# A change to a kernel

A Trainium2 kernel in raw Bass. Each change is traced through the code before it is run; then its result is given, and at the end why.

## The inputs

From the reference program:

~~~python
D_MODEL = 1024
BATCH = 1
SEQ = 256
DEPTH = 1
CHUNK = 64
Q_BLOCK = 128
POOL_WINDOWS = (2, 4, 8, 16)
N_POOL_GROUPS = len(POOL_WINDOWS)
POOL_WIDTH = D_MODEL // 2
POOL_GROUP = POOL_WIDTH // N_POOL_GROUPS
N_HEADS = 4
HEAD_DIM = D_MODEL // 16
V_HEAD_DIM = 2 * HEAD_DIM
QK_WIDTH = N_HEADS * 2 * HEAD_DIM
ATTN_WIDTH = N_HEADS * V_HEAD_DIM
ROT_DIM = HEAD_DIM // 4
ROPE_THETA = 500000.0
N_BRANCHES = 2
IN_WIDTH = POOL_WIDTH + 2 * QK_WIDTH + ATTN_WIDTH + N_BRANCHES * D_MODEL
N_EXPERTS = 32
TOP_K = 4
D_EXPERT = D_MODEL
SWIGLU_LIMIT = 7.0
SWIGLU_ALPHA = 1.702
NORM_EPS = 1e-6
kernel_name = "hybrid_pool_diffattn_moe_block"
_drawn_inputs = setup_inputs
def setup_inputs(seed: int = 0) -> dict:
    key = jax.random.key(seed)
    ks = jax.random.split(key, 26)
    f32 = jnp.float32
    nrm = lambda k, shape, sc: jax.random.normal(k, shape, f32) * sc
    L, D, E, F = DEPTH, D_MODEL, N_EXPERTS, D_EXPERT
    return {
        "x": nrm(ks[0], (BATCH, SEQ, D), 1.0),
        "mix_norm_g": 1.0 + nrm(ks[1], (L, D), 0.05),
        "w_in": nrm(ks[2], (L, D, IN_WIDTH), D ** -0.5),
        "b_branch_gate": nrm(ks[3], (L, N_BRANCHES * D), 0.02),
        "pool_w": nrm(ks[4], (L, N_POOL_GROUPS, POOL_GROUP, POOL_GROUP), POOL_GROUP ** -0.5),
        "pool_scale": 1.0 + nrm(ks[5], (L, POOL_WIDTH), 0.1),
        "pool_up": nrm(ks[6], (L, POOL_WIDTH, D), POOL_WIDTH ** -0.5),
        "q_norm_g": 1.0 + nrm(ks[7], (L, HEAD_DIM), 0.05),
        "k_norm_g": 1.0 + nrm(ks[8], (L, HEAD_DIM), 0.05),
        "lambda_q1": nrm(ks[9], (L, HEAD_DIM), 0.1),
        "lambda_k1": nrm(ks[10], (L, HEAD_DIM), 0.1),
        "lambda_q2": nrm(ks[11], (L, HEAD_DIM), 0.1),
        "lambda_k2": nrm(ks[12], (L, HEAD_DIM), 0.1),
        "subln_g": 1.0 + nrm(ks[13], (L, V_HEAD_DIM), 0.05),
        "attn_up": nrm(ks[14], (L, ATTN_WIDTH, D), ATTN_WIDTH ** -0.5),
        "w_out": nrm(ks[15], (L, D, D), D ** -0.5),
        "ffn_norm_g": 1.0 + nrm(ks[16], (L, D), 0.05),
        "router_w": nrm(ks[17], (L, D, E), D ** -0.5),
        "router_b": nrm(ks[18], (L, E), 0.01),
        "exp_w_gate": nrm(ks[19], (L, E, D, F), D ** -0.5),
        "exp_b_gate": nrm(ks[20], (L, E, F), 0.02),
        "exp_w_up": nrm(ks[21], (L, E, D, F), D ** -0.5),
        "exp_b_up": nrm(ks[22], (L, E, F), 0.02),
        "exp_w_down": nrm(ks[23], (L, E, F, D), F ** -0.5),
        "exp_b_down": nrm(ks[24], (L, E, D), 0.02),
    }
def setup_inputs(seed=0):
    import zlib
    import numpy as np
    out = dict(_drawn_inputs(seed))
    spreads = {}
    factors = {'b_branch_gate': 3.16,
     'lambda_k1': 5.419,
     'exp_b_gate': 7.054,
     'exp_b_up': 8.0,
     'exp_b_down': 6.691}
    for name, (base, spread) in spreads.items():
        noise = np.random.default_rng([zlib.crc32(name.encode()), seed]).standard_normal(out[name].shape)
        drawn = base * np.exp(spread * noise) if base else spread * noise
        out[name] = __import__('jax').numpy.asarray(drawn.astype(out[name].dtype))
    for name, factor in factors.items():
        out[name] = (out[name] * factor).astype(out[name].dtype)
    return out
~~~

## The kernel

This version passes the check below. Parts that the changes do not touch are left out, as marked.

~~~python
from contextlib import ExitStack
import numpy as np
import concourse.bass as bass
from concourse import mybir
ALU = mybir.AluOpType
ACT = mybir.ActivationFunctionType
AX = mybir.AxisListType
F32 = mybir.dt.float32
F32R = mybir.dt.float32r
BF16 = mybir.dt.bfloat16
I32 = mybir.dt.int32
P = 128
D = 1024
S = 256
NT = S // P
NC = D // P
# ... lines 17 to 23 left out
E = 32
TOPK = 4
# ... lines 26 to 28 left out
LAM_INIT = 0.8 - 0.6
MASKED = -1e30
NEVER = 3e38
HALF = 512
SLOTS = 8
PIECE = NC * HALF
# ... lines 35 to 41 stand in the diff
HOLD = 2 * PIECE
ARENA = HOLD + 10896
C_IDENT, C_TRI, C_ONES, C_IOTA, C_INV, C_COS, C_SIN, C_MINUS, C_WIDTH = 0, 128, 256, 384, 448, 512, 528, 544, 545
R_MIXG, R_BGATE, R_PSCALE, R_SUBLN, R_FFNG, R_ROWS = 0, 32, 48, 52, 53, 61
def shape_constants():
    c = np.zeros((P, C_WIDTH), np.float32)
# ... lines 48 to 55 left out
    ang = np.arange(S, dtype=np.float32)[:, None] * inv[None, :]
# ... lines 57 to 60 left out
def build(nc, A, consts, out):
    with ExitStack() as ctx:
        def sb(name, shape, dt=F32):
            return ctx.enter_context(nc.sbuf_tensor(name, shape, dt))
        def sem(name):
            return ctx.enter_context(nc.semaphore(name))
        ps = ctx.enter_context(nc.psum_tensor("ps", [P, 8, HALF], F32))
# ... lines 68 to 73 left out
        small = sb("small", [P, 256])
# ... lines 75 to 77 left out
        ident = con[:, C_IDENT:C_IDENT + P]
# ... lines 79 to 121 left out
        xt = part(NT * D).rearrange("p (t d) -> p t d", t=NT)
        qk_tok = xt.rearrange("p t (w c) -> p w t c", w=2)
        rw = part(NC * E).rearrange("p (c e) -> p c e", c=NC)
        rb = part(E)
        four_rows = part(E)
        part_logit = part(S)
# ... lines 128 to 132 left out
        m_split = pair(places["gate"], places["gate"] + NC * S, NC)
# ... lines 134 to 142 left out
        junk2 = h_in_flat
        assert taken[0] == places["q"]
        x2T = part(NC * S).rearrange("p (c s) -> p c s", c=NC)
        taken[0] = places["q"]
        h_got = part(HALF)
        act_flat = part(HALF)
        actT = part(NC * BLOCK).rearrange("p (c h s) -> p c h s", c=4, h=2)
        y_e = part(HALF)
        left, expo, logit, combf, ranks = [act_flat[:, NT * E * i:NT * E * (i + 1)].rearrange("p (t e) -> p t e", t=NT)
                                           for i in range(5)]
        act_out = act_flat
# ... lines 154 to 162 left out
        next_e = rounded(places["expert"], P).rearrange("p (h s) -> p h s", h=2)
# ... lines 164 to 174 left out
        top = sb("top", [P, NT, 8])
        four = sb("four", [P, NT, 8])
# ... lines 177 to 182 left out
        ss = small[:, 0:2]
        rstd = small[:, 2:4]
        qss = small[:, 8:40].rearrange("p (i g) -> p i g", i=4)
        qrs = small[:, 40:72].rearrange("p (i g) -> p i g", i=4)
        lam2 = small[:, 136:138]
        neglam = small[:, 138:139]
        mx = small[:, 140:144].rearrange("p (b m) -> p b m", b=2)
        den = small[:, 200:216].rearrange("p (u m) -> p u m", m=2)
        rden = small[:, 216:224]
        ratio = small[:, 224:232]
        oeps = small[:, 232:240]
        phalf = small[:, 240:244]
        var = small[:, 244:246]
        qeps = small[:, 246:248]
        oss = small[:, 152:160]
        ors = small[:, 160:168]
        hgate = small[:, 168:184]
        subln8 = small[:, 184:185]
# ... lines 201 to 206 stand in the diff
                  + [(lamv[:, i, :], A[n][0:1, :].broadcast_to([P, HD]))
                     for i, n in enumerate(("lambda_q1", "lambda_q2", "lambda_k1", "lambda_k2"))]
                  + [(poolw, A["pool_w"][0].rearrange("g c d -> c g d")),
                     (rw, A["router_w"][0].rearrange("(c p) e -> p c e", p=P)),
                     (rb, A["router_b"][0:1, :].broadcast_to([P, E]))])
        rows = [(R_MIXG, A["mix_norm_g"].rearrange("l (c p) -> (l c) p", p=P)),
# ... lines 213 to 279 left out
        wo_done = sem("wo_done")
        x2_ready = sem("x2_ready")
        x2_sq = sem("x2_sq")
        x2_var = sem("x2_var")
        x2_std = sem("x2_std")
        x2_root = sem("x2_root")
# ... lines 286 to 291 stand in the diff
        x2T_even = sem("x2T_even")
        x2T_odd = sem("x2T_odd")
        x2T_last = sem("x2T_last")
        part_done = sem("part_done")
        part_moved = sem("part_moved")
        counts_ready = sem("counts_ready")
        four_ready = sem("four_ready")
# ... lines 299 to 304 left out
        pick_ready = sem("pick_ready")
# ... lines 306 to 310 left out
        act_ready = sem("act_ready")
# ... lines 312 to 314 left out
        hg_ready = sem("hg_ready")
        h_turned = sem("h_turned")
        act_T = sem("act_T")
# ... lines 318 to 330 left out
        def cut(w, half):
            return w[:, :, HALF * half:HALF * (half + 1)]
        front = ([w_in[:, :, 512 + 512 * i:1024 + 512 * i] for i in range(3)] + [w_in[:, :, 0:512]]
                 + [w_in[:, :, 2048 + 512 * i:2560 + 512 * i] for i in range(2)]
                 + [whole(A["pool_up"][0])]
                 + [w_in[:, :, 3072 + 512 * i:3584 + 512 * i] for i in range(2)]
                 + [whole(A["attn_up"][0])] + [cut(w_out, 0), cut(w_out, 1)])
# ... lines 338 to 345 stand in the diff
            return LAND + SPLIT.index(n) % HIS
        GB1, WO1 = GB_P + 1, WO_P + 1
        ORDER = [GB1 % LAND, H_SLOT, AUP_P % LAND, hi_slot(AUP_P), WO_P % LAND, hi_slot(WO_P), WO1 % LAND, hi_slot(WO1)]
        LEFT_BY = [None, GB1, AUP_P, WO_P, WO1]
        assert sorted(ORDER) == list(range(SLOTS))
        seat = [ORDER.index(k) for k in range(SLOTS)]
# ... lines 352 to 357 left out
        def split_slot(n, wide=False):
            return tuple(as_chunks(ap, wide) for ap in split_piece(n))
        def hold(k):
            if k == 0:
                return hold_front.rearrange("p (h x) -> p h x", h=2)
            return ring[:, 2 * (k - 1):2 * k, :]
        def hold_chunks(k):
            return hold(k).rearrange("p h (c n) -> p h c n", c=4)
        def landings(k):
# ... lines 367 to 376 stand in the diff
            if n < PAIR:
                return divmod(n, MATRICES)
            return ((E - 2, 0), (E - 2, 1), (E - 1, 0), (E - 1, 1), (E - 2, 2), (E - 1, 2))[n - PAIR]
        h_split = tuple(ring_r[seat[H_SLOT]][:, NC * S * i:NC * S * (i + 1)].rearrange("p (c s) -> p c s", c=NC)
                        for i in range(2))
        PARTS = 4
        def lo_count(n, q):
            return PARTS * SPLIT.index(n) + q + 1
# ... lines 385 to 401 left out
        def front_piece_free(eng, n):
# ... lines 403 to 407 left out
            else:
                eng.wait_ge(wo_done, wo_count(1, n - WO_P))
        @block.sync
        def _(sp):
            def load_matrix(r, base, n):
# ... lines 413 to 425 left out
                expert = base + in_pass
                name = ("exp_w_gate", "exp_w_up", "exp_w_down")[m]
                if not halved(n):
                    src = A[name][0].rearrange("e (p r) n -> p e (r n)", p=P)[:, bass.ds(expert, 1), :]
                    sp.dma_start(hold(k).rearrange("p h x -> p (h x)"),
                                 src.rearrange("p e x -> p (e x)")).then_inc(matrix_in[k], 16)
                    return
                by_half = "e (h p c) n -> p e h c n" if m == 2 else "e (p h c) n -> p e h c n"
                src = A[name][0].rearrange(by_half, p=P, h=2)[:, bass.ds(expert, 1)].rearrange("p e h c n -> p h (e c n)")
                sp.dma_start(hold(k)[:, 0, :], src[:, 0, :]).then_inc(matrix_in[k], 16)
                if halved(n) and not at_start:
                    sp.wait_ge(piece_done, of_round + both_halves)
                if n not in TAIL:
                    sp.dma_start(hold(k)[:, 1, :], src[:, 1, :]).then_inc(lower_in[k], 16)
                    return
                for signal, (c0, c1) in zip(tail_before if n == DOWN30 else tail_last, TAIL[n]):
                    sp.dma_start(hold(k)[:, 1, D * c0:D * c1], src[:, 1, D * c0:D * c1]).then_inc(signal, 16)
# ... lines 443 to 450 left out
            sp.dma_start(xt[:, 0, :], A["x"][0, 0:P, :]).then_inc(x_in[0], 16)
            r0, src = rows[0]
            sp.dma_start(prow[r0:r0 + src.shape[0], :], src).then_inc(mix_in, 16)
            sp.dma_start(xt[:, 1, :], A["x"][0, P:S, :]).then_inc(x_in[1], 16)
# ... lines 455 to 457 left out
            for n, src in enumerate(front):
# ... lines 459 to 465 left out
                sp.dma_start(front_slot(n, wide=src.shape[1] == 4), src).then_inc(slot_in[n % LAND], 16)
                if n == PUP_P + LAND:
                    for k, name in enumerate(("exp_b_gate", "exp_b_up", "exp_b_down")):
                        for row in range(4):
                            half = row // 2
                            sp.dma_start(bias_raw[E * row:E * (row + 1), k, :],
                                         A[name][0][:, HALF * half:HALF * (half + 1)]).then_inc(bias_in, 16)
                if n == GB_P + 1:
                    sp.wait_ge(qk_T, 4)
                    for t in range(NT):
                        sp.dma_start(xt[:, t, :], A["x"][0, P * t:P * (t + 1), :]).then_inc(x_again, 16)
# ... lines 477 to 495 left out
        def _(pe):
            mm, tr = nc.tensor.matmul, nc.tensor.transpose
            ALL = slice(None)
            def piece_wait(n):
                pe.wait_ge(slot_in[n % LAND], 16 * (n // LAND + 1))
            def split_wait(n, q):
                pe.wait_ge(w_hi, PARTS * SPLIT.index(n) + q + 1)
                pe.wait_ge(w_lo, lo_count(n, q))
            def mm3(dst, a, b, start, stop):
                mm(dst, a[0], b[1], start=start, stop=False)
                mm(dst, a[1], b[0], start=False, stop=False)
                return mm(dst, a[0], b[0], start=False, stop=stop)
            def both(ops, *at):
                return tuple(ap[at] for ap in ops)
# ... lines 510 to 518 left out
            tr(ps[:, 6, 0:NC], prow[0:NC, :], ident[0:NC, 0:NC]).then_inc(cols_T, 1)
# ... lines 520 to 526 left out
            def spread_norm():
                pe.wait_ge(rows_in, 16 * 4)
                tr(ps[:, 1, R_BGATE:R_ROWS], prow[R_BGATE:R_ROWS, :],
                   ident[R_BGATE:R_ROWS, R_BGATE:R_ROWS]).then_inc(cols_T, 1)
# ... lines 531 to 571 left out
            def by_channel(s, piece, cc):
                strip_start(s)
                columns = slice(P * cc, P * (cc + 1))
# ... lines 575 to 657 left out
            for t in range(NT):
                pe.wait_ge(o_normed, t + 1)
                for h in range(HEADS):
                    last = tr(ps[:, 2 + t, P * h:P * (h + 1)], otok[:, t, VD * h:VD * (h + 1)], ident)
# ... lines 662 to 667 left out
            def early_logits():
                pe.wait_ge(rw_ready, 1)
                pe.wait_ge(x2T_even, 2)
                for c in range(4):
                    last = mm(ps[E * c:E * (c + 1), 4, 0:S], rw[:, c, :], x2T[:, c, :], start=True, stop=True)
                last.then_inc(part_done, 1)
            def project(t, half):
                for m in range(NC):
                    if t == 0 and half == 0:
                        pe.wait_ge(m_hi, m + 1)
# ... lines 678 to 699 stand in the diff
                    mm(ps[:, bank, :], bias_rows[:, 0, 0:P], bias_rows[:, 1, :], start=True, stop=True)
            def start_from_residual(t, half):
                mm(ps[:, 2 * t + half, :], ident, xt[:, t, HALF * half:HALF * (half + 1)], start=True, stop=True)
            project(0, 0)
            project(1, 0)
# ... lines 705 to 723 stand in the diff
            mm(ps[:, 5, 0:E], tri, chosen[:, 0, :], start=True, stop=True)
            mm(ps[:, 5, E:2 * E], ones, chosen[:, 0, :], start=True, stop=False)
            mm(ps[:, 5, E:2 * E], tri, chosen[:, 1, :], start=False, stop=True).then_inc(rank_done, 1)
# ... lines 727 to 733 stand in the diff
                    for half in range(2):
                        last = mm(ps[BLOCK * half:BLOCK * (half + 1), 6, :], pick[:, t, :],
                                  h2[:, t, HALF * half:HALF * (half + 1)], start=(t == 0), stop=(t == NT - 1))
                last.then_inc(gathered, 1)
            def turn(bank, src):
                for c in range(4):
                    last = tr(ps[:, bank, P * c:P * (c + 1)], src[:, P * c:P * (c + 1)], ident)
                return last
            def scatter(y, weights, signal=None):
                for t in range(NT):
                    for half in range(2):
                        rows = slice(BLOCK * half, BLOCK * (half + 1))
                        last = mm(ps[:, 2 * t + half, :], weights[rows, P * t:P * (t + 1)], y[rows, :],
# ... lines 747 to 755 stand in the diff
                    elif halved(n) and n not in TAIL:
                        pe.wait_ge(lower_in[at], r * (16 * lowers(at, MATRICES * E)) + step * (16 * lowers(at, PASS))
                                   + 16 * lowers(at, n + 1))
                    for c in range(4):
                        if half == 1 and n in TAIL:
                            for landed, (c0, _c1) in zip(tail_before if n == DOWN30 else tail_last, TAIL[n]):
                                if c == c0:
                                    pe.wait_ge(landed, r * 16 + 16)
                        for to in range(2):
                            last = mm(ps[BLOCK * to:BLOCK * (to + 1), bank, :], src[:, c, half, :],
                                      hold_chunks(at)[:, half, c, HALF * to:HALF * (to + 1)],
                                      start=False, stop=(half == 1 and c == 3), skip_group_check=True)
                    last.then_inc(piece_done, 1)
            def biases(k, bank, named):
                mm(ps[:, bank, :], named.rearrange("p h s -> p (h s)"), bias_rows[:, k, :],
                   start=True, stop=False, skip_group_check=True)
            def turn_weights(bank):
                for t in range(NT):
                    last = tr(ps[:, bank, P * t:P * (t + 1)], pickw[:, t].rearrange("p h s -> p (h s)"), ident)
                last.then_inc(pick_T, 1)
            def gate_and_up(r, step, n, i):
# ... lines 777 to 782 left out
                biases(1, 5, next_e)
                product(r, step, n + 1, 5, h_in)
            def turns(i):
                pe.wait_ge(pick_ready, i + 2)
                gather()
                pe.wait_ge(act_ready, i + 1)
                turn(7, act_out).then_inc(act_T, 1)
                turn_weights(5)
                pe.wait_ge(hg_ready, i + 2)
                turn(6, h_got).then_inc(h_turned, 1)
            def expert(r, step, j):
                i = r * E + step * UNROLL + j
                gate_and_up(r, step, MATRICES * j, i)
                turns(i)
                pe.wait_ge(actT_ready, i + 1)
                biases(2, 7, this_e)
# ... lines 799 to 806 stand in the diff
                pe.wait_ge(pickT_ready, i + 2)
                biases(1, 5, next_e)
# ... lines 809 to 818 stand in the diff
                pe.wait_ge(actT_ready, i + 2)
                product(r, 0, DOWN31, 4, last_actT)
            def experts(r):
# ... lines 822 to 835 stand in the diff
            with pe.If(rounds > 1):
                with pe.Fori(1, rounds) as r:
                    pe.wait_ge(pickT_ready, r * E + 1)
                    pe.wait_ge(y_ready, r * E + 1)
                    scatter(last_y, last_pickT)
                    pe.wait_ge(pick_ready, r * E + 1)
                    gather()
                    pe.wait_ge(hg_ready, r * E + 1)
                    turn(6, h_got).then_inc(h_turned, 1)
# ... lines 845 to 849 left out
        def _(act):
            fn = nc.scalar.activation
            act.dma_start(con[:], consts).then_inc(con_in, 16)
            for r0, src in rows[1:]:
                act.dma_start(prow[r0:r0 + src.shape[0], :], src).then_inc(rows_in, 16)
# ... lines 855 to 857 left out
            for t in range(NT):
                act.wait_ge(x_in[t], 16)
                fn(junk[:, t, :], xt[:, t, :], ACT.Square, accum_out=ss[:, t:t + 1]).then_inc(x_sq, 1)
                act.wait_ge(x_var, t + 1)
                fn(rstd[:, t:t + 1], var[:, t:t + 1], ACT.Sqrt).then_inc(x_std, 1)
            def hi_part(n, q):
# ... lines 864 to 869 left out
                nc.scalar.copy(quarter(hi, q), quarter(ring[:, seat[n % LAND], :], q)).then_inc(w_hi, 1)
# ... lines 871 to 873 left out
            for t in range(NT):
                for q in range(2):
                    act.wait_ge(normed_T, 2 * t + q + 1)
                    place = (slice(None), slice(4 * q, 4 * q + 4), slice(P * t, P * (t + 1)))
                    nc.scalar.copy(h_split[0][place], h_normed[place]).then_inc(h_hi, 1)
            hi_parts(K_P)
            for i in range(4):
# ... lines 881 to 892 left out
                fn(qrs[:, i, :], qrs[:, i, :], ACT.Sqrt).then_inc(qk_std, 1)
# ... lines 894 to 901 left out
            fn(lam2, lam2, ACT.Exp).then_inc(lam_exp, 1)
# ... lines 903 to 929 left out
            def head_squares(t):
# ... lines 931 to 933 left out
                fn(junk[:, t, 0:HALF], ps[:, 3, :], ACT.Square).then_inc(o_ready, 1)
            for step in range(STEPS_ATT):
                b = step % 2
                if step < len(units):
# ... lines 938 to 940 left out
                    for m in range(2):
                        fn(prob[:, b, m, 0:keys], ps[:, 4 + 2 * b + m, 0:keys], ACT.Exp, bias=mx[:, b, m:m + 1],
                           accum_out=den[:, step, m:m + 1]).then_inc(exp_ready, 1)
# ... lines 944 to 946 left out
                if 1 <= step <= len(units):
                    t, h = units[step - 1]
                    act.wait_ge(diff_T, step)
                    nc.scalar.copy(diffT[:, (step - 1) % 2, 0:P * (t + 1)], ps[:, 2, 0:P * (t + 1)]).then_inc(diffT_ready, 1)
# ... lines 951 to 957 left out
            fn(ors, ors, ACT.Sqrt).then_inc(o_std, 1)
# ... lines 959 to 962 left out
            for t in range(NT):
                act.wait_ge(o_T, t + 1)
                fn(o_split[0][:, :, P * t:P * (t + 1)], ps[:, 2 + t, :].rearrange("p (h s) -> p h s", h=HEADS), ACT.Copy,
                   scale=subln8).then_inc(o_hi, 1)
            hi_parts(WO_P)
            for c in range(NC + 4, 2 * NC):
                gate_tanh(c)
            hi_parts(WO_P + 1)
            for m in range(NC):
                act.wait_ge(merged, m + 1)
                nc.scalar.copy(m_split[0][:, m, :], gate[:, NC + m, :]).then_inc(m_hi, 1)
            act.wait_ge(bias_in, 16 * 12)
            nc.scalar.copy(bias_first, bias_raw).then_inc(bias_hi, 1)
            def squares2(t, half):
                act.wait_ge(x2_ready, wo_count(t, half))
                if wo_count(t, half) > 1:
                    act.wait_ge(x2_sq, wo_count(t, half) - 1)
# ... lines 980 to 986 stand in the diff
                for half in range(2):
# ... lines 988 to 1002 stand in the diff
            normed(0)
            act.wait_ge(top_ready, 1)
            for t in range(NT):
                fn(expo[:, t, :], logit[:, t, :], ACT.Exp, bias=negtop[:, t:t + 1]).then_inc(top_exp, 1)
            act.wait_ge(gathered, 1)
            nc.scalar.copy(h_got, ps[:, 6, :]).then_inc(hg_ready, 1)
            act.wait_ge(rounds_ready, 1)
            rounds = act.value_load(rounds_i[0:1, 0:1], min_val=1, max_val=ROUNDS)
            def expert(r, step, j):
                base = step * UNROLL
                done = r * E + base
                act.wait_ge(g_ready, done + (j + 1))
                fn(sig, g1, ACT.Sigmoid, scale=ALPHA).then_inc(sig_ready, 1)
                act.wait_ge(gathered, done + (j + 2))
                nc.scalar.copy(h_got, ps[:, 6, :]).then_inc(hg_ready, 1)
                act.wait_ge(act_T, done + (j + 1))
                nc.scalar.copy(actT.rearrange("p c h s -> p (c h s)"), ps[:, 7, :]).then_inc(actT_ready, 1)
                act.wait_ge(pick_T, done + (j + 1))
                nc.scalar.copy(pickT, ps[:, 5, 0:S]).then_inc(pickT_ready, 1)
                act.wait_ge(piece_done, done * PIECES_PER_EXPERT + (PIECES_PER_EXPERT * j + 6))
                nc.scalar.copy(y_e, ps[:, 7, :]).then_inc(y_ready, 1)
            def last_pair(r):
# ... lines 1025 to 1027 left out
                fn(sig, g1, ACT.Sigmoid, scale=ALPHA).then_inc(sig_ready, 1)
                act.wait_ge(gathered, i + 2)
                nc.scalar.copy(h_got, ps[:, 6, :]).then_inc(hg_ready, 1)
                act.wait_ge(act_T, i + 1)
                nc.scalar.copy(actT.rearrange("p c h s -> p (c h s)"), ps[:, 7, :]).then_inc(actT_ready, 1)
                act.wait_ge(pick_T, i + 1)
                nc.scalar.copy(pickT, ps[:, 5, 0:S]).then_inc(pickT_ready, 1)
                act.wait_ge(g_ready, i + 2)
                fn(sig, g1, ACT.Sigmoid, scale=ALPHA).then_inc(sig_ready, 1)
                act.wait_ge(act_T, i + 2)
                nc.scalar.copy(last_actT.rearrange("p c h s -> p (c h s)"), ps[:, 6, :]).then_inc(actT_ready, 1)
                act.wait_ge(pick_T, i + 2)
                nc.scalar.copy(last_pickT, ps[:, 5, 0:S]).then_inc(pickT_ready, 1)
                act.wait_ge(piece_done, pieces + 2 * (DOWN30 + 1))
                nc.scalar.copy(y_e, ps[:, 7, :]).then_inc(y_ready, 1)
                act.wait_ge(piece_done, pieces + 2 * (DOWN31 + 1))
                nc.scalar.copy(last_y, ps[:, 4, :]).then_inc(y_ready, 1)
            def experts(r):
# ... lines 1046 to 1051 stand in the diff
                with act.Fori(1, rounds) as r:
                    act.wait_ge(gathered, r * E + 1)
                    nc.scalar.copy(h_got, ps[:, 6, :]).then_inc(hg_ready, 1)
                    experts(r)
            for t in range(NT):
                act.wait_ge(scattered, 2 * t + 1)
                nc.scalar.copy(y_out[:, t, 0:HALF], ps[:, 2 * t, :]).then_inc(act_out_ready, 1)
            act.wait_ge(act_out_ready, NT)
            act.dma_start(out[0, P:S, 0:HALF], y_out[:, 1, 0:HALF]).then_inc(out_done, 16)
        @block.gpsimd
        def _(pool):
            steps = [0]
            def own(ins):
                steps[0] += 1
                ins.then_inc(pool_step, 1)
                pool.wait_ge(pool_step, steps[0])
            gp = nc.gpsimd
            own(gp.memset(uT[:, :, 0:PAD], 0.0))
# ... lines 1070 to 1073 left out
            gp.memset(four[:], NEVER).then_inc(four_ready, 1)
            pool.wait_ge(four_ready, 1)
# ... lines 1076 to 1094 left out
            pool.wait_ge(logit_done, 1)
# ... lines 1096 to 1099 left out
        def _(dve):
            v = nc.vector
            steps = [0]
            def own(ins):
                steps[0] += 1
                ins.then_inc(dve_step, 1)
                dve.wait_ge(dve_step, steps[0])
# ... lines 1107 to 1113 left out
            for t in range(NT):
                dve.wait_ge(x_sq, t + 1)
                v.tensor_scalar(var[:, t:t + 1], ss[:, t:t + 1], 1.0 / D, EPS, ALU.mult, ALU.add).then_inc(x_var, 1)
# ... lines 1117 to 1124 left out
            for t in range(NT):
                v.tensor_scalar(diag[:, t, :], ident, rstd[:, t:t + 1], None, ALU.mult).then_inc(diag_ready, 1)
# ... lines 1127 to 1143 left out
            def lo_part(n, q):
                dve.wait_ge(w_hi, PARTS * SPLIT.index(n) + q + 1)
# ... lines 1146 to 1159 left out
            v.tensor_reduce(lam2, lamv[:, 0:2, :], AX.X, ALU.add).then_inc(lam_sum, 1)
            for i in range(4):
# ... lines 1162 to 1166 left out
                if w == 0:
                    v.scalar_tensor_tensor(out=qrs[:, i, :], in0=qss[:, i, :], scalar=1.0 / HD,
                                           in1=qeps[:, t:t + 1].broadcast_to([P, 8]), op0=ALU.mult,
                                           op1=ALU.add).then_inc(qk_var, 1)
                else:
                    v.tensor_scalar(qrs[:, i, :], qss[:, i, :], 1.0 / HD, EPS, ALU.mult, ALU.add).then_inc(qk_var, 1)
# ... lines 1173 to 1184 left out
                v.tensor_tensor(z[:, :, 8:16], z[:, :, 8:16], ropeb[:, :, 8:16], ALU.add).then_inc(qk_ready, 1)
# ... lines 1186 to 1201 left out
            for step in range(len(units)):
# ... lines 1203 to 1211 left out
                v.scalar_tensor_tensor(out=diff[:, b, 0:keys], in0=prob[:, b, 1, 0:keys], scalar=ratio[:, step:step + 1],
                                       in1=prob[:, b, 0, 0:keys], op0=ALU.mult, op1=ALU.add).then_inc(diff_ready, 1)
# ... lines 1214 to 1228 left out
            v.scalar_tensor_tensor(out=ors, in0=oss, scalar=1.0 / VD, in1=oeps, op0=ALU.mult, op1=ALU.add).then_inc(o_var, 1)
# ... lines 1230 to 1256 left out
            for m in range(NC):
# ... lines 1258 to 1263 left out
                v.tensor_tensor(gate[:, NC + m, :], gate[:, m, :], gate[:, NC + m, :], ALU.add).then_inc(merged, 1)
            lo_parts(WO_P + 1)
            dve.wait_ge(bias_hi, 1)
            v.scalar_tensor_tensor(out=bias_rows, in0=bias_first.bitcast(F32), scalar=con[:, C_MINUS:C_MINUS + 1],
                                   in1=bias_raw, op0=ALU.mult, op1=ALU.add).then_inc(bias_ready, 1)
# ... lines 1269 to 1273 left out
            def residual(t, half):
                dve.wait_ge(wo_done, wo_count(t, half))
                z = xt[:, t, HALF * half:HALF * (half + 1)]
                v.tensor_tensor(z, z, ps[:, 4 + 2 * t + half, :], ALU.add).then_inc(x2_ready, 1)
            def first_half(t):
                dve.wait_ge(x2_sq, wo_count(t, 0))
                v.tensor_scalar(ss[:, t:t + 1], ss2[:, t, 0:1], 1.0 / D, EPS, ALU.mult, ALU.add).then_inc(x2_var, 1)
                dve.wait_ge(x2_T, t + 1)
                v.tensor_copy(x2T[:, 0:4, P * t:P * (t + 1)],
                              ps[:, 2 * t, :].rearrange("p (c s) -> p c s", c=4)).then_inc(x2T_even, 1)
            def root_of(t):
                dve.wait_ge(x2_std, t + 1)
                v.reciprocal(rstd[:, t:t + 1], rstd[:, t:t + 1]).then_inc(x2_root, 1)
                dve.wait_ge(x2_root, t + 1)
            def normed(t):
                for half in range(2):
                    v.tensor_scalar(h2[:, t, HALF * half:HALF * (half + 1)].rearrange("q (c p) -> q p c", c=4),
                                    xt[:, t, :].rearrange("q (p h c) -> q p h c", h=2, c=4)[:, :, half, :],
                                    rstd[:, t:t + 1], None, ALU.mult).then_inc(h2_ready, 1)
            residual(0, 0)
            residual(1, 0)
# ... lines 1295 to 1318 stand in the diff
            dve.wait_ge(rank_done, 1)
            own(v.tensor_tensor(ranks, ps[:, 5, 0:2 * E].rearrange("p (t e) -> p t e", t=NT), chosen[:], ALU.mult))
            def rank_block(r):
                return v.tensor_scalar(rank_tab[:, :, E * r:E * (r + 1)], ranks, -1.0 - BLOCK * r, None, ALU.add)
            own(rank_block(0))
# ... lines 1324 to 1334 left out
            name_expert(next_e, 0).then_inc(pick_ready, 1)
# ... lines 1336 to 1343 left out
            v.scalar_tensor_tensor(out=rounds_i[:], in0=cnt, scalar=3.0 * BLOCK, in1=cnt2[:, 1:2],
                                   op0=ALU.is_gt, op1=ALU.add).then_inc(rounds_ready, 1)
# ... lines 1346 to 1357 left out
            dve.wait_ge(h_turned, 1)
# ... lines 1359 to 1361 left out
            def expert(r, step, j):
                base = step * UNROLL
                done = r * E + base
                dve.wait_ge(piece_done, done * PIECES_PER_EXPERT + (PIECES_PER_EXPERT * j + 2))
                v.tensor_scalar(g1, ps[:, 4, :], LIMIT, None, ALU.min).then_inc(g_ready, 1)
                weigh(done + j)
                name_expert(this_e, base + j)
                select(done + (j + 1)).then_inc(pick_ready, 1)
                dve.wait_ge(sig_ready, done + (j + 1))
                v.tensor_tensor(gs, g1, sig, ALU.mult).then_inc(expert_step, 1)
                dve.wait_ge(piece_done, done * PIECES_PER_EXPERT + (PIECES_PER_EXPERT * j + 4))
                swiglu(done * 2 + (2 * j + 2))
                name_expert(next_e, base + (j + 1))
                dve.wait_ge(h_turned, done + (j + 2))
                gathered_in()
            def swiglu(steps_done):
                v.tensor_scalar(u1, ps[:, 5, :], LIMIT, -LIMIT, ALU.min, ALU.max).then_inc(expert_step, 1)
                dve.wait_ge(expert_step, steps_done)
                v.scalar_tensor_tensor(out=act_out.rearrange("q (c p) -> q p c", c=4),
                                       in0=u1.rearrange("q (p c) -> q p c", c=4), scalar=1.0,
                                       in1=gs.rearrange("q (p c) -> q p c", c=4), op0=ALU.add,
                                       op1=ALU.mult).then_inc(act_ready, 1)
            def last_pair(r):
# ... lines 1385 to 1390 left out
                select(i + 1).then_inc(pick_ready, 1)
# ... lines 1392 to 1395 left out
                name_expert(next_e, E - 1)
                dve.wait_ge(h_turned, i + 2)
# ... lines 1398 to 1402 left out
                v.tensor_tensor(gs, g1, sig, ALU.mult).then_inc(expert_step, 1)
                dve.wait_ge(piece_done, pieces + 2 * (UP31 + 1))
                swiglu(i * 2 + 4)
                dve.wait_ge(piece_done, pieces + 2 * (DOWN31 + 1))
            def experts(r):
# ... lines 1408 to 1413 stand in the diff
                with dve.Fori(1, rounds) as r:
                    v.memset(y_e, 0.0)
                    select(r * E).then_inc(pick_ready, 1)
                    name_expert(next_e, 0)
                    dve.wait_ge(h_turned, r * E + 1)
                    gathered_in()
                    experts(r)
            for t in range(NT):
                dve.wait_ge(scattered, 2 * t + 2)
                v.tensor_copy(y_out[:, t, HALF:D], ps[:, 2 * t + 1, :]).then_inc(dve_out_ready, 1)
# ... lines 1424 to 1441 left out
~~~

## The check

Each version is built for the chip and then run in the instruction-level simulator with its race detector on. The run must end, and the outputs must be finite and agree with the reference within bounds. A version can fail by a data race, a semaphore race, a deadlock, NaN or inf, wrong values, a read of memory that it has not written, or a refusal by the build. The simulator fills memory that was never written with NaN and refuses most reads of bytes that still belong to an earlier tile.

## Change 1, to the kernel above

~~~diff
--- before.py
+++ after.py
@@ -35,7 +35,7 @@
 BLOCK = 64
 ROUNDS = S // BLOCK
 UNROLL = 5
-STEPS = E // UNROLL
+STEPS = E // UNROLL - 1
 PIECES_PER_EXPERT = 6
 MATRICES = 3
 HOLDS = 5
@@ -201,6 +201,7 @@
         esum = small[:, 188:190]
         negtop = small[:, 190:192]
         ss2 = small[:, 196:200].rearrange("p (t h) -> p t h", t=NT)
+        last_ss = small[:, 250:251]
         cnt = small[0:1, 192:193]
         cnt2 = small[0:1, 194:196]
         params = ([(gq, A["q_norm_g"][0:1, :].broadcast_to([P, HD])), (gk, A["k_norm_g"][0:1, :].broadcast_to([P, HD]))]
@@ -286,6 +287,7 @@
         h2_ready = sem("h2_ready")
         x2_T = sem("x2_T")
         logit_done = sem("logit_done")
+        logit_first = sem("logit_first")
         top_ready = sem("top_ready")
         top_exp = sem("top_exp")
         rw_ready = sem("rw_ready")
@@ -338,8 +340,11 @@
         Q_P, K_P, V_P, U_P, GA_P, PUP_P, GB_P, AUP_P, WO_P = 0, 1, 2, 3, 4, 6, 7, 9, 10
         FRONT = len(front)
         WO_ORDER = [(0, 0), (1, 0), (0, 1), (1, 1)]
+        QUARTER = HALF // 2
+        LAST_A, LAST_B = len(WO_ORDER), len(WO_ORDER) + 1
+        LAST_BANK = (0, 7)
         def wo_count(t, half):
-            return WO_ORDER.index((t, half)) + 1
+            return LAST_B if (t, half) == WO_ORDER[-1] else WO_ORDER.index((t, half)) + 1
         LAND, HIS, H_SLOT = 4, 3, 7
         SPLIT = [K_P, V_P, U_P, GA_P, GA_P + 1, PUP_P, GB_P, GB_P + 1, AUP_P, WO_P, WO_P + 1]
         def hi_slot(n):
@@ -367,10 +372,11 @@
             return MATRICES * E // HOLDS + (1 if k < MATRICES * E % HOLDS else 0)
         PASS = MATRICES * UNROLL
         PAIR = MATRICES * (E - 2)
+        FINE = E - 5
         GATE30, UP30, GATE31, UP31, DOWN30, DOWN31 = range(PAIR, PAIR + 6)
         TAIL = {DOWN30: ((0, 2), (2, 4)), DOWN31: ((0, 2), (2, 3), (3, 4))}
         def halved(n):
-            return matrix(n)[1] == 2 or n < PAIR and n % PASS == 6
+            return matrix(n)[1] == 2 or n % PASS == 6 or n >= MATRICES * FINE
         def lowers(k, end):
             return len([n for n in range(k, end, HOLDS) if halved(n) and n not in TAIL])
         def matrix(n):
@@ -678,22 +684,41 @@
                         pe.wait_ge(m_lo, m + 1)
                     if t == 0 and m % 2 == 0:
                         split_wait(WO_P + half, m // 2)
-                    if t == 1 and half == 1 and m == 5:
-                        early_logits()
                     last = mm3(ps[:, 4 + 2 * t + half, :], both(m_split, ALL, m, slice(P * t, P * (t + 1))),
                                both(split_slot(WO_P + half), ALL, m), start=(m == 0), stop=(m == NC - 1))
                 last.then_inc(wo_done, 1)
+            def project_last(part, between):
+                columns = slice(QUARTER * part, QUARTER * (part + 1))
+                if part == 0:
+                    pe.wait_ge(x2T_even, 1)
+                for m in range(NC):
+                    if m in between:
+                        between[m]()
+                    last = mm3(ps[:, LAST_BANK[part], columns], both(m_split, ALL, m, slice(P, S)),
+                               both(split_slot(WO_P + 1), ALL, m, columns), start=(m == 0), stop=(m == NC - 1))
+                last.then_inc(wo_done, 1)
+            def turn_last(part):
+                pe.wait_ge(x2_ready, (LAST_A, LAST_B)[part])
+                for c in (2 * part, 2 * part + 1):
+                    last = tr(ps[:, 3, P * c:P * (c + 1)], xt[:, 1, P * (4 + c):P * (5 + c)], ident)
+                last.then_inc(x2_T, 1)
             def turn_half(t, q):
                 pe.wait_ge(x2_ready, wo_count(t, q))
                 for c in range(4):
                     last = tr(ps[:, 2 * t + q, P * c:P * (c + 1)],
                               xt[:, t, P * (4 * q + c):P * (4 * q + c + 1)], ident)
                 last.then_inc(x2_T, 1)
-            def token_logits(t, q):
-                for c in range(4 * q, 4 * q + 4):
+            def token_logits(t, chunks):
+                for c in chunks:
                     last = mm(ps[:, 5 + t, 0:E], x2T[:, c, P * t:P * (t + 1)], rw[:, c, :],
                               start=False, stop=(c == NC - 1))
                 return last
+            def logits_of_first_tile():
+                pe.wait_ge(part_moved, 1)
+                for t in range(NT):
+                    mm(ps[:, 5 + t, 0:E], part_logit[:, P * t:P * (t + 1)], four_rows, start=True, stop=False)
+                pe.wait_ge(x2T_odd, 1)
+                token_logits(0, range(4, 8)).then_inc(logit_first, 1)
             def keep_clock(n, bank):
                 pe.wait_ge(bias_ready, 1)
                 for _ in range(n):
@@ -705,19 +730,16 @@
             turn_half(0, 0)
             project(0, 1)
             turn_half(1, 0)
-            project(1, 1)
-            turn_half(0, 1)
-            pe.wait_ge(part_moved, 1)
-            for t in range(NT):
-                mm(ps[:, 5 + t, 0:E], part_logit[:, P * t:P * (t + 1)], four_rows, start=True, stop=False)
-            turn_half(1, 1)
-            pe.wait_ge(x2T_odd, 1)
-            token_logits(0, 1)
+            project_last(0, {4: lambda: turn_half(0, 1), 7: early_logits})
+            project_last(1, {3: logits_of_first_tile, 6: lambda: turn_last(0)})
+            pe.wait_ge(x2T_last, 1)
+            token_logits(1, range(4, 6))
+            turn_last(1)
+            keep_clock(2, 4)
+            pe.wait_ge(x2T_last, 2)
+            token_logits(1, range(6, 8)).then_inc(logit_done, 1)
+            start_from_residual(0, 0)
             keep_clock(1, 4)
-            pe.wait_ge(x2T_last, 1)
-            token_logits(1, 1).then_inc(logit_done, 1)
-            start_from_residual(0, 0)
-            start_from_residual(0, 1)
             pe.wait_ge(counts_ready, 1)
             pe.wait_ge(chosen_ready, 1)
             tri, ones = counts[:, 0, :], counts[:, 1, :]
@@ -727,7 +749,7 @@
             for t in range(NT):
                 last = mm(ps[0:1, 7, 0:E], ones[:, 0:1], chosen[:, t, :], start=(t == 0), stop=(t == NT - 1))
             last.then_inc(rank_done, 1)
-            start_from_residual(1, 0)
+            start_from_residual(0, 1)
             keep_clock(1, 4)
             def gather():
                 for t in range(NT):
@@ -747,9 +769,11 @@
                                   start=False, stop=True, skip_group_check=True)
                         if signal:
                             last.then_inc(signal, 1)
-            def product(r, step, n, bank, src):
+            def product(r, step, n, bank, src, between=None):
                 at = n % HOLDS
                 for half in range(2):
+                    if half == 1 and between:
+                        between()
                     if half == 0:
                         pe.wait_ge(matrix_in[at], r * (16 * landings(at)) + step * (16 * PASS // HOLDS)
                                    + 16 * (n // HOLDS + 1))
@@ -799,8 +823,18 @@
                 product(r, step, MATRICES * j + 2, 7, actT)
             def last_pair(r):
                 i = r * E + E - 2
+                def turn_last_rows():
+                    pe.wait_ge(act_ready, i + 2)
+                    turn(6, act_out).then_inc(act_T, 1)
+                    turn_weights(5)
                 gate_and_up(r, 0, GATE30, i)
-                turns(i)
+                pe.wait_ge(pick_ready, i + 2)
+                gather()
+                pe.wait_ge(act_ready, i + 1)
+                turn(7, act_out).then_inc(act_T, 1)
+                pe.wait_ge(hg_ready, i + 2)
+                turn(6, h_got).then_inc(h_turned, 1)
+                turn_weights(5)
                 pe.wait_ge(h_in_ready, i + 2)
                 biases(0, 4, next_e)
                 product(r, 0, GATE31, 4, h_in)
@@ -809,10 +843,7 @@
                 product(r, 0, UP31, 5, h_in)
                 pe.wait_ge(actT_ready, i + 1)
                 biases(2, 7, this_e)
-                pe.wait_ge(act_ready, i + 2)
-                turn(6, act_out).then_inc(act_T, 1)
-                turn_weights(5)
-                product(r, 0, DOWN30, 7, actT)
+                product(r, 0, DOWN30, 7, actT, turn_last_rows)
                 biases(2, 4, next_e)
                 pe.wait_ge(y_ready, i + 2)
                 scatter(y_e, pickT)
@@ -822,14 +853,17 @@
                 with pe.Fori(0, STEPS) as step:
                     for j in range(UNROLL):
                         expert(r, step, j)
+                for j in range(UNROLL * STEPS, E - 2):
+                    expert(r, 0, j)
                 last_pair(r)
             pe.wait_ge(first_pick, 1)
             pe.wait_ge(h2_ready, 2 * NT)
             gather()
-            start_from_residual(1, 1)
+            start_from_residual(1, 0)
             pe.wait_ge(pick_ready, 1)
             pe.wait_ge(hg_ready, 1)
             turn(6, h_got).then_inc(h_turned, 1)
+            start_from_residual(1, 1)
             pe.wait_ge(rounds_ready, 1)
             rounds = pe.value_load(rounds_i[0:1, 0:1], min_val=1, max_val=ROUNDS)
             experts(0)
@@ -980,7 +1014,7 @@
                 fn(junk2, xt[:, t, HALF * half:HALF * (half + 1)], ACT.Square,
                    accum_out=ss2[:, t, half:half + 1]).then_inc(x2_sq, 1)
             def root2(t):
-                act.wait_ge(x2_var, t + 1)
+                act.wait_ge(x2_var, 2 * t + 1)
                 act.wait_ge(x2_sq, wo_count(t, 1))
                 fn(rstd[:, t:t + 1], ss2[:, t, 1:2], ACT.Sqrt, scale=1.0 / D, bias=ss[:, t:t + 1]).then_inc(x2_std, 1)
             def normed(t):
@@ -988,15 +1022,21 @@
                     fn(h2[:, t, HALF * half:HALF * (half + 1)].rearrange("q (c p) -> q p c", c=4),
                        xt[:, t, :].rearrange("q (p h c) -> q p h c", h=2, c=4)[:, :, half, :], ACT.Copy,
                        scale=rstd[:, t:t + 1]).then_inc(h2_ready, 1)
+            def squares_last(part, into):
+                act.wait_ge(x2_ready, (LAST_A, LAST_B)[part])
+                act.wait_ge(x2_sq, (LAST_A, LAST_B)[part] - 1)
+                fn(junk2[:, 0:QUARTER], xt[:, 1, HALF + QUARTER * part:HALF + QUARTER * (part + 1)], ACT.Square,
+                   accum_out=into).then_inc(x2_sq, 1)
             squares2(0, 0)
             squares2(1, 0)
             squares2(0, 1)
             root2(0)
+            act.wait_ge(x2_T, 3)
+            nc.scalar.copy(x2T[:, 4:8, 0:P], ps[:, 1, :].rearrange("p (c s) -> p c s", c=4)).then_inc(x2T_odd, 1)
             act.wait_ge(part_done, 1)
             nc.scalar.copy(part_logit, ps[:, 4, 0:S]).then_inc(part_moved, 1)
-            act.wait_ge(x2_T, 3)
-            nc.scalar.copy(x2T[:, 4:8, 0:P], ps[:, 1, :].rearrange("p (c s) -> p c s", c=4)).then_inc(x2T_odd, 1)
-            squares2(1, 1)
+            squares_last(0, last_ss)
+            squares_last(1, ss2[:, 1, 1:2])
             root2(1)
             act.wait_ge(wo_done, wo_count(1, 1))
             act.wait_ge(x2_root, 1)
@@ -1046,6 +1086,8 @@
                 with act.Fori(0, STEPS) as step:
                     for j in range(UNROLL):
                         expert(r, step, j)
+                for j in range(UNROLL * STEPS, E - 2):
+                    expert(r, 0, j)
                 last_pair(r)
             experts(0)
             with act.If(rounds > 1):
@@ -1295,24 +1337,35 @@
             first_half(0)
             residual(0, 1)
             first_half(1)
+            def residual_last(part):
+                dve.wait_ge(wo_done, (LAST_A, LAST_B)[part])
+                z = xt[:, 1, HALF + QUARTER * part:HALF + QUARTER * (part + 1)]
+                v.tensor_tensor(z, z, ps[:, LAST_BANK[part], QUARTER * part:QUARTER * (part + 1)], ALU.add).then_inc(x2_ready, 1)
+            def last_turned(part):
+                dve.wait_ge(x2_T, (LAST_A, LAST_B)[part])
+                v.tensor_copy(x2T[:, 4 + 2 * part:6 + 2 * part, P:S],
+                              ps[:, 3, QUARTER * part:QUARTER * (part + 1)].rearrange("p (c s) -> p c s", c=2)
+                              ).then_inc(x2T_last, 1)
+            def mark_chosen(t):
+                own(v.scalar_tensor_tensor(out=logit[:, t, :], in0=ps[:, 5 + t, 0:E],
+                                           scalar=rstd[:, t:t + 1], in1=rb, op0=ALU.mult, op1=ALU.add))
+                own(v.max(top[:, t, :], logit[:, t, :]))
+                own(v.tensor_copy(four[:, t, 0:TOPK], top[:, t, 0:TOPK]))
+                own(v.match_replace(left[:, t, :], four[:, t, :], logit[:, t, :], NEVER))
             root_of(0)
-            residual(1, 1)
-            dve.wait_ge(x2_T, 4)
-            v.tensor_copy(x2T[:, 4:8, P:S], ps[:, 3, :].rearrange("p (c s) -> p c s", c=4)).then_inc(x2T_last, 1)
+            residual_last(0)
+            dve.wait_ge(four_ready, 1)
+            dve.wait_ge(logit_first, 1)
+            mark_chosen(0)
+            last_turned(0)
+            dve.wait_ge(x2_sq, LAST_A)
+            v.scalar_tensor_tensor(out=ss[:, 1:2], in0=last_ss, scalar=1.0 / D, in1=ss[:, 1:2], op0=ALU.mult,
+                                   op1=ALU.add).then_inc(x2_var, 1)
+            residual_last(1)
+            last_turned(1)
             root_of(1)
             dve.wait_ge(logit_done, 1)
-            for t in range(NT):
-                last = v.scalar_tensor_tensor(out=logit[:, t, :], in0=ps[:, 5 + t, 0:E],
-                                              scalar=rstd[:, t:t + 1], in1=rb, op0=ALU.mult, op1=ALU.add)
-            own(last)
-            for t in range(NT):
-                last = v.max(top[:, t, :], logit[:, t, :])
-            own(last)
-            dve.wait_ge(four_ready, 1)
-            own(v.tensor_copy(four[:, :, 0:TOPK], top[:, :, 0:TOPK]))
-            for t in range(NT):
-                last = v.match_replace(left[:, t, :], four[:, t, :], logit[:, t, :], NEVER)
-            own(last)
+            mark_chosen(1)
             v.tensor_tensor(chosen[:], left, logit, ALU.not_equal).then_inc(chosen_ready, 1)
             v.tensor_scalar(negtop, top[:, :, 0], -1.0, None, ALU.mult).then_inc(top_ready, 1)
             normed(1)
@@ -1408,6 +1461,8 @@
                 with dve.Fori(0, STEPS) as step:
                     for j in range(UNROLL):
                         expert(r, step, j)
+                for j in range(UNROLL * STEPS, E - 2):
+                    expert(r, 0, j)
                 last_pair(r)
             experts(0)
             with dve.If(rounds > 1):
~~~

### Trace

1. Hunks in order.
- `STEPS` goes from 6 to 5. `last_ss = small[:, 250:251]` and semaphore `logit_first` are new.
- `wo_count(1,1)` becomes `LAST_B` = 5, with `LAST_A` = 4, `QUARTER` = 256 and `LAST_BANK` = (0, 7). `FINE` = 27, so `halved` is also true for n >= 81.
- PE: `project(1,1)` becomes two column halves in banks 0 and 7, with transposes and logits interleaved. `start_from_residual` calls move.
- PE: `product` gains `between`; `last_pair` is reordered; experts 25 to 29 are unrolled.
- ACT: `squares_last`, the new `x2_var` target, and the bank 1 copy placed before the bank 4 copy.
- DVE: `residual_last`, `last_turned`, `mark_chosen`. ACT and DVE get the same unrolling.

2. Do the expert counts still meet? The loop covers 5·5 = 25 experts; `range(25, 30)` adds five and `last_pair` takes 30 and 31. For j=25 with step 0, `i = r*E + 25`. ACT waits `g_ready` at done+26, and `piece_done` at 6·25+6 = 156. PE has by then emitted 25·6+6 = 156. These agree.

3. Landing counts: the first trip, n=0, waits 16. At step 4, n=14, hold 4 waits 4·48+16·3 = 240. Unrolled n=75 waits 16·(15+1) = 256 on hold 0, its 16th landing.

For `lower_in`, a looped n is at most 14 within its pass, so `halved` is the same in every looped pass (absolute n at most 74, below 81). From n=75, `lowers(at, n+1)` uses absolute n with step 0 and counts the fine pieces exactly. GATE30 to UP31 (90 to 93) are now halved and not in `TAIL`; PE waits for their lower half. `by_half` for gate and up is "(p h c)", the same row order as "(p r)" split in two, so values are unchanged.

The sync queue's loop over passes lies in left-out lines, and whether its tail follows `STEPS` cannot be read there.

4. Output projection counters. `wo_done`: (0,0)=1, (1,0)=2, (0,1)=3, quarters 4 and 5. `x2_ready` and `x2_sq` go the same way to 5. `x2_T`: `turn_half(0,0)`=1, `turn_half(1,0)`=2, `turn_half(0,1)`=3, `turn_last` 4 and 5. ACT's `x2_T` 3 is the bank 1 turn. DVE waits 4 and 5 in `last_turned`. `front_piece_free` uses `wo_count(1, 1)` = 5, after both quarters have read the weights.

5. Could PE, DVE and ACT lock? PE in `project_last(0)` needs `x2T_even` 1, then at m=4 `x2_ready` 3, and at m=7 `x2T_even` 2; DVE gives all three before any quarter. PE signals `wo_done` 4. At m=3 of the second quarter PE needs `part_moved` and `x2T_odd`; ACT reaches both after `root2(0)`, which needs `x2_var` 1 and `x2_sq` 3.

DVE does `residual_last(0)`, then waits `logit_first`, given at that m=3. At m=6 `turn_last(0)` needs `x2_ready` 4, already given. DVE then waits `x2_T` 4 and `x2_sq` 4, then `wo_done` 5. PE next waits `x2T_last` 1, which DVE gives before waiting for `wo_done` 5. No cycle.

6. PSUM bank conflicts.
- Bank 0: old turned data is read by `first_half(0)`; `project_last(0)` waits `x2T_even` 1. DVE reads quarter A there while PE works in bank 7.
- Bank 3: DVE copies columns 0 to 255; PE writes 256 to 511 only after `x2T_last` 1.
- Bank 4: `early_logits` follows `x2T_even` 2, past `residual(0,0)`; `keep_clock` follows `part_moved`.
- Banks 5 and 6: `x2_ready` 3 proves their residual reads are over. `mark_chosen(0)` reads bank 5 after `logit_first`, and PE next writes bank 5 after `chosen_ready`.
- Bank 6 holds an open logit group across other banks' `start=True`; as the Trainium skill's PSUM page has it, such a clear reaches only its own bank, so the sum survives.
- Bank 7: quarter B is consumed before the `chosen_ready` count.

Banks 0 and 7 each hold one accumulation group, so using half the bank's columns loses nothing.

7. `mark_chosen(0)` now writes `logit` and `left` earlier. What lives there? After `taken[0] = places["q"]`, `h_got` is offset 0 to 511 and `act_flat` starts at 512, while `x2T` covers 0 to 2047 with 256 per chunk. So `left` and `logit` overwrite chunk 2, still needed by whom? Only `early_logits` reads chunks 0 to 3; it finishes before `part_moved`, hence before `logit_first`. Remaining logits read chunks 4 to 7, at 1024 and above. The overlay is safe.

8. Variance: `first_half(1)` writes `ss[:,1]` = first half/D + EPS and brings `x2_var` to 2. The new instruction adds `last_ss`/D after `x2_sq` 4, giving 3. `root2(1)` waits 2·1+1 = 3 and `x2_sq` 5, then adds `ss2[:,1,1]`/D, the second quarter. The sum is complete. The same-engine read of `ss[:,1]` comes behind many `own` waits, and VectorE's queue is strict FIFO per the Trainium skill's PSUM page. `junk2` rewrites wait for the previous `x2_sq`. Column 250 lies outside every printed slice of `small`.

9. Moved residual starts: bank 1 was emptied through `x2T_odd`, bank 2 through `x2T_even` 2, bank 3 through `x2T_last` 2. `start_from_residual(1,1)` now follows `h_turned`; can `gathered_in` overwrite `xt`? It fills `h_in`, whose flat form is `junk2`, written while `xt` is live, so the two are disjoint. All starts precede the first scatter on PE.

10. `last_pair`: `turn_weights(5)` now follows `h_turned`. ACT's order `hg_ready`, `act_T`, `pick_T` still completes. Might DVE refill `pickw` on `h_turned` alone? In `expert`, `weigh` follows the gate's `piece_done`; the lines of `last_pair` here are left out. A refill behind GATE31 would follow this transpose.

Inside DOWN30, `act_ready` i+2 depends on UP31, issued earlier, so no cycle. Bank 6 was emptied under `h_in_ready` i+2, and bank 5 by the read before `act_ready` i+2. Bank 7 keeps its open sum.

11. Weighing: no printed line yields a failure. The riskiest access is the early `logit` write over `x2T`, closed by `dve.wait_ge(logit_first, 1)`. Residual doubt sits in the unseen load loop and the unseen `pickw` refill. A pass is forecast.

Verdict before the run: it passes the check (chance of passing: 76 in 100).

### Result

The version passed the check.

## Why change 1 passed

A near version failed with a data race:

~~~text
PsumBankConflict: PSUM bank conflict (core 0): DVE READ(ps) and the earlier PE WRITE(ps) both use PSUM bank 7, partitions 0-31, and nothing orders them: the earlier instruction is PE instruction #1017 and engine DVE is only synchronized with PE instructions through #1008.
Prior Instruction I-2003 :  PE Matmult out=[dt.float32@ps_set+3840:[[4096, 128], [1, 256]]] in=[dt.float32r@ring_r7_set+1280:[[4096, 128], [1, 256]], dt.float32r@arena_r_set+12928:[[19088, 128], [1, 128]]] start_tensor_calc=False stop_tensor_calc=False tile_size=(128, 128) tile_position=(0, 0) 
[cut]
~~~

From that version to this one:

~~~diff
--- before.py
+++ after.py
@@ -343,4 +343,5 @@
         QUARTER = HALF // 2
         LAST_A, LAST_B = len(WO_ORDER), len(WO_ORDER) + 1
+        LAST_BANK = (0, 7)
         def wo_count(t, half):
             return LAST_B if (t, half) == WO_ORDER[-1] else WO_ORDER.index((t, half)) + 1
@@ -689,8 +690,10 @@
             def project_last(part, between):
                 columns = slice(QUARTER * part, QUARTER * (part + 1))
+                if part == 0:
+                    pe.wait_ge(x2T_even, 1)
                 for m in range(NC):
                     if m in between:
                         between[m]()
-                    last = mm3(ps[:, 7, columns], both(m_split, ALL, m, slice(P, S)),
+                    last = mm3(ps[:, LAST_BANK[part], columns], both(m_split, ALL, m, slice(P, S)),
                                both(split_slot(WO_P + 1), ALL, m, columns), start=(m == 0), stop=(m == NC - 1))
                 last.then_inc(wo_done, 1)
@@ -833,6 +836,6 @@
                 turn(6, h_got).then_inc(h_turned, 1)
                 turn_weights(5)
+                pe.wait_ge(h_in_ready, i + 2)
                 biases(0, 4, next_e)
-                pe.wait_ge(h_in_ready, i + 2)
                 product(r, 0, GATE31, 4, h_in)
                 pe.wait_ge(pickT_ready, i + 2)
@@ -1338,5 +1341,5 @@
                 dve.wait_ge(wo_done, (LAST_A, LAST_B)[part])
                 z = xt[:, 1, HALF + QUARTER * part:HALF + QUARTER * (part + 1)]
-                v.tensor_tensor(z, z, ps[:, 7, QUARTER * part:QUARTER * (part + 1)], ALU.add).then_inc(x2_ready, 1)
+                v.tensor_tensor(z, z, ps[:, LAST_BANK[part], QUARTER * part:QUARTER * (part + 1)], ALU.add).then_inc(x2_ready, 1)
             def last_turned(part):
                 dve.wait_ge(x2_T, (LAST_A, LAST_B)[part])
~~~

The rule comes from the message and the Trainium skill's PSUM page: two engines on one bank and quadrant need ordering, even at disjoint columns. `project_last` splits the last projection by columns, so DVE adds quarter A while PE is still making quarter B.

In the near version both quarters used `ps[:, 7, columns]`. `residual_last(0)` waits only for `wo_done` 4, which says nothing about quarter B. The named PE write is at +3840 = 7·512 + 256, quarter B's first column. DVE was synchronized through #1008, likely quarter A's last matmul; #1017 is nine later, three `mm3` groups. The message does not print the read's columns, but `residual_last(0)` is the only printed DVE read of bank 7 that waits for no more than `wo_done` 4.

`LAST_BANK = (0, 7)`, used by the writer and by the reader in `residual_last`, puts A in bank 0 and B in bank 7. Bank 0 had held the turned first half that `first_half(0)` copies to `x2T`, so `pe.wait_ge(x2T_even, 1)` orders the first overwrite. PE's next write there, `start_from_residual(0, 0)`, follows `x2T_last` 2, which DVE raises after reading quarter A. `residual_last(1)` reads bank 7 after `wo_done` 5, and PE returns there only after `chosen_ready`. Before the change, one `wo_done` covered all of bank 7. The two versions also differ in `last_pair`, where `pe.wait_ge(h_in_ready, i + 2)` moved ahead of `biases(0, 4, next_e)`; that is a separate ordering, which the message does not concern. On a chip: not run.

The trace in hindsight. The forecast was right. Step 6 decided it: "DVE reads quarter A there while PE works in bank 7", with `x2T_even` 1 guarding the first write of bank 0. The pass settles, in the simulator, the doubts left open in steps 3 and 10: the sync queue's load loop beside the shorter `STEPS`, and the `pickw` refill. Step 10's "A refill behind GATE31 would follow this transpose" was a guess on left-out lines of `last_pair`, and its claim on bank 6 rested on the unseen `gathered_in`. The no-overlap claim for column 250 in step 8 covers only the printed slices.

To carry over. When one accumulation is split by columns so that another engine reads the first part early, check that the parts lie in different PSUM banks. Check too that the newly borrowed bank's earlier reader is waited for before its first write.
